# A change to a kernel

A Trainium2 kernel in Tile for eight cores. Each change is traced through the code before it is run; then its result is given, and at the end why.

## The inputs

From the reference program:

~~~python
D_MODEL = 1024
BATCH = 1
SEQ = 512
DEPTH = 2
CHUNK = 64
Q_BLOCK = 128
EPS = 1e-6
GLA_WIDTH = D_MODEL // 2
GLA_HEADS = 4
GLA_DK = GLA_WIDTH // 2 // GLA_HEADS
GLA_DV = GLA_WIDTH // GLA_HEADS
GLA_RANK = 16
GLA_TAU = 16.0
DIFF_WIDTH = D_MODEL - GLA_WIDTH
DIFF_HEADS = 4
DIFF_DH = DIFF_WIDTH // DIFF_HEADS // 2
DIFF_DV = 2 * DIFF_DH
D_FF = ((8 * D_MODEL // 3 + 127) // 128) * 128
CONV_W = 3
IN_SPLITS = (GLA_HEADS * GLA_DK, GLA_HEADS * GLA_DK, GLA_WIDTH, GLA_WIDTH, GLA_RANK,
             2 * DIFF_HEADS * DIFF_DH, 2 * DIFF_HEADS * DIFF_DH, DIFF_HEADS * DIFF_DV)
IN_COLS = sum(IN_SPLITS)
kernel_name = "hybrid_gla_diffattn_convffn_chunk_causal"
_drawn_inputs = setup_float32
def setup_float32(seed: int = 0) -> dict:
    key = jax.random.key(0)
    ks = jax.random.split(key, 20)
    f32 = jnp.float32
    nrm = lambda k, shape, s: jax.random.normal(k, shape, f32) * s
    res_scale = (2 * DEPTH) ** -0.5
    return {
        "x": jax.random.normal(ks[0], (BATCH, SEQ, D_MODEL), f32),
        "norm1_g": 1.0 + nrm(ks[1], (DEPTH, D_MODEL), 0.02),
        "w_in": nrm(ks[2], (DEPTH, D_MODEL, IN_COLS), D_MODEL ** -0.5),
        "gla_w_gk_up": nrm(ks[3], (DEPTH, GLA_RANK, GLA_HEADS * GLA_DK), GLA_RANK ** -0.5),
        "gla_b_gk": nrm(ks[4], (DEPTH, GLA_HEADS * GLA_DK), 0.1),
        "gla_norm_g": 1.0 + nrm(ks[5], (DEPTH, GLA_DV), 0.02),
        "diff_q_norm_g": 1.0 + nrm(ks[6], (DEPTH, DIFF_DH), 0.02),
        "diff_k_norm_g": 1.0 + nrm(ks[7], (DEPTH, DIFF_DH), 0.02),
        "diff_lam_q1": nrm(ks[8], (DEPTH, DIFF_DH), 0.1),
        "diff_lam_k1": nrm(ks[9], (DEPTH, DIFF_DH), 0.1),
        "diff_lam_q2": nrm(ks[10], (DEPTH, DIFF_DH), 0.1),
        "diff_lam_k2": nrm(ks[11], (DEPTH, DIFF_DH), 0.1),
        "diff_sub_g": 1.0 + nrm(ks[12], (DEPTH, DIFF_DV), 0.02),
        "w_out": nrm(ks[13], (DEPTH, D_MODEL, D_MODEL), D_MODEL ** -0.5 * res_scale),
        "norm2_g": 1.0 + nrm(ks[14], (DEPTH, D_MODEL), 0.02),
        "ffn_w_up": nrm(ks[15], (DEPTH, D_MODEL, 2 * D_FF), D_MODEL ** -0.5),
        "ffn_conv_w": nrm(ks[16], (DEPTH, CONV_W, 2 * D_FF), CONV_W ** -0.5),
        "ffn_conv_b": nrm(ks[17], (DEPTH, 2 * D_FF), 0.02),
        "ffn_w_down": nrm(ks[18], (DEPTH, D_FF, D_MODEL), D_FF ** -0.5 * res_scale),
    }
def setup_float32(seed=0):
    import zlib
    import numpy as np
    out = dict(_drawn_inputs(seed))
    spreads = {}
    factors = {'norm1_g': 3.041,
     'gla_b_gk': 4.268,
     'gla_norm_g': 8.0,
     'diff_q_norm_g': 7.536,
     'diff_k_norm_g': 7.431,
     'diff_lam_q1': 4.458,
     'diff_lam_q2': 3.177,
     'diff_lam_k2': 4.015,
     'diff_sub_g': 21.966,
     'norm2_g': 4.877,
     'ffn_conv_b': 4.993}
    for name, (base, spread) in spreads.items():
        noise = np.random.default_rng([zlib.crc32(name.encode()), seed]).standard_normal(out[name].shape)
        drawn = base * np.exp(spread * noise) if base else spread * noise
        out[name] = __import__('jax').numpy.asarray(drawn.astype(out[name].dtype))
    for name, factor in factors.items():
        out[name] = (out[name] * factor).astype(out[name].dtype)
    return out
def setup_inputs():
    return {k: jnp.asarray(v).astype(jnp.bfloat16) for k, v in setup_float32(0).items()}
~~~

## The kernel

This version passes the check below.

~~~python
import math
import numpy as np
import concourse.bass as bass
from concourse import mybir
from concourse.masks import make_identity
BF = mybir.dt.bfloat16
F16 = mybir.dt.float16
F32 = mybir.dt.float32
OP = mybir.AluOpType
AF = mybir.ActivationFunctionType
AX = mybir.AxisListType
CORES = ("core_a", "core_b", "hbm")
XS = 16.0
EPS = 1e-6
NEG = -1e30
T = 256
NB = (8, 8, 6)
def input_shard_spec():
    return {
        "x": (None, None, CORES),
        "norm1_g": (None, CORES),
        "norm2_g": (None, CORES),
        "w_out": (None, None, CORES),
        "ffn_w_down": (None, None, CORES),
    }
def kernel(tc, ins, outs):
    nc = tc.nc
    out = outs[0]
    pid = nc.partition_id()
    sel = pid // 4
    h = pid % 4
    from contextlib import ExitStack
    with ExitStack() as st:
        const = st.enter_context(tc.sbuf_pool(name="const", bufs=1))
        wts = st.enter_context(tc.sbuf_pool(name="wts", bufs=1))
        rx = st.enter_context(tc.sbuf_pool(name="rx", bufs=1))
        wk = st.enter_context(tc.sbuf_pool(name="wk", bufs=2))
        wf = st.enter_context(tc.sbuf_pool(name="wf", bufs=3))
        wk1 = st.enter_context(tc.sbuf_pool(name="wk1", bufs=1))
        pA = st.enter_context(tc.psum_pool(name="pA", bufs=6))
        pB = st.enter_context(tc.psum_pool(name="pB", bufs=2))
        def psA(shape, dt=F32):
            return pA.tile(shape, dt, name="psA", tag="A")
        def psB(shape, dt=F32):
            return pB.tile(shape, dt, name="psB", tag="B")
        K = tc.keep_in_program_order
        xin = const.tile([128, 4, 128], BF, name="xin")
        nc.sync.dma_start(out=xin[:], in_=ins["x"][0].rearrange("(p t) f -> p t f", t=4))
        rowsA = const.tile([4, 128], BF, name="rowsA")
        nc.scalar.dma_start(out=rowsA[0:2, :], in_=ins["norm1_g"][:, :])
        nc.scalar.dma_start(out=rowsA[2:4, :], in_=ins["norm2_g"][:, :])
        w0 = wts.tile([128, 8, 400], BF, name="win0")
        nc.scalar.dma_start(out=w0[:, :, 256:272], in_=ins["w_in"][0][:, 1536:1552].rearrange("(k p) n -> p k n", p=128))
        cnp = np.zeros((128, 130), np.float32)
        for a in range(128):
            for b in range(128):
                if a // 64 == b // 64 and a > b:
                    cnp[a, b] = 1.0 / 16
        cnp[:64, 128] = 1.0 / 16
        cnp[64:, 129] = 1.0 / 16
        ctab = nc.inline_tensor(cnp)
        c32 = const.tile([128, 130], F32, name="c32")
        wsrc = const.tile([128, 512], BF, name="wsrc")
        nc.vector.memset(wsrc[:], 1.0)
        idb = const.tile([128, 128], BF, name="idb")
        make_identity(nc, idb[:])
        def warm(n):
            pw = psB([128, 512])
            for _ in range(n):
                K(nc.tensor.matmul(pw[:], wsrc[:, 0:128], wsrc[:], start=True, stop=True))
        def dep(later, earlier, sync=False):
            tc.add_manual_dep(later.ins, earlier.ins.name, mybir.DependencyInfo(
                mybir.DependencyClass.Sync if sync else mybir.DependencyClass.NoSync,
                mybir.DependencyReason.DATA), reason="order")
        def load_win(l, after=None):
            w = w0 if l == 0 else wts.tile([128, 8, 400], BF, name=f"win{l}")
            src = ins["w_in"][l]
            o1 = h * 64 + sel * 1552 + sel * h * 64
            o2 = h * 64 + 256 + sel * (1616 - 256) + sel * h * 64
            o3 = 1024 + h * 128 + sel * 1040
            o4 = 512 + h * 128 + sel * 2064
            for d0, n, o in ((0, 64, o1), (64, 64, o2), (128, 128, o3), (272, 128, o4)):
                d = nc.sync.dma_start(out=w[:, :, d0:d0 + n],
                                      in_=src[:, bass.ds(o, n)].rearrange("(k p) n -> p k n", p=128))
                if after is not None:
                    dep(d, after, True)
            if l > 0:
                dep(nc.sync.dma_start(out=w[:, :, 256:272],
                                      in_=src[:, 1536:1552].rearrange("(k p) n -> p k n", p=128)), after, True)
            return w
        def load_rest(l, after):
            wu = wts.tile([128, 8, 704], BF, name=f"wu{l}")
            ds = []
            for hv in range(2):
                ds.append(nc.sync.dma_start(
                    out=wu[:, :, hv * 352:hv * 352 + 352],
                    in_=ins["ffn_w_up"][l][:, bass.ds(pid * 352 + hv * 2816, 352)].rearrange(
                        "(k p) n -> p k n", p=128)))
            wo = wts.tile([128, 8, 128], BF, name=f"wo{l}")
            ds.append(nc.sync.dma_start(out=wo[:], in_=ins["w_out"][l].rearrange("(p t) n -> p t n", t=8)))
            wd = []
            wdv = ins["ffn_w_down"][l].rearrange("(r q) n -> r q n", r=8)
            for i in range(3):
                t = wts.tile([128, NB[i], 128], BF, name=f"wd{l}{i}")
                ds.append(nc.sync.dma_start(out=t[:], in_=wdv[:, 128 * i:128 * i + 16 * NB[i], :].rearrange(
                    "r (a b) n -> r a (b n)", a=16)))
                wd.append(t)
            for d in ds:
                dep(d, after, True)
            return wo, wu, wd
        win = [load_win(0), None]
        rest = [None, None]
        rowsB = const.tile([8, 128], BF, name="rowsB")
        rowsC = const.tile([16, 352], BF, name="rowsC")
        lamv = const.tile([1, 4, 128], BF, name="lamv")
        wgk = const.tile([17, 2, 64], BF, name="wgk")
        def load_small():
            nc.sync.dma_start(out=c32[:], in_=ctab[:, :])
            nc.sync.dma_start(out=wgk[0:16, :, :],
                              in_=ins["gla_w_gk_up"][:, :, bass.ds(h * 64, 64)].rearrange("l r d -> r l d"))
            nc.sync.dma_start(out=wgk[16:17, :, :],
                              in_=ins["gla_b_gk"][:, bass.ds(h * 64, 64)].rearrange("(o l) d -> o l d", o=1))
            for k, nm in enumerate(("diff_lam_q1", "diff_lam_k1", "diff_lam_q2", "diff_lam_k2")):
                nc.sync.dma_start(out=lamv[0:1, k, :], in_=ins[nm][:, :].rearrange("(o l) d -> o (l d)", o=1))
            nc.sync.dma_start(out=rowsB[0:2, :], in_=ins["gla_norm_g"][:, :])
            nc.sync.dma_start(out=rowsB[2:4, :], in_=ins["diff_sub_g"][:, :])
            for j in range(2):
                nc.sync.dma_start(out=rowsB[4:6, 64 * j:64 * j + 64], in_=ins["diff_q_norm_g"][:, :])
                nc.sync.dma_start(out=rowsB[6:8, 64 * j:64 * j + 64], in_=ins["diff_k_norm_g"][:, :])
            cwv = ins["ffn_conv_w"][:, :, :].rearrange("l j (h n) -> (l j h) n", h=2)
            cbv = ins["ffn_conv_b"][:, :].rearrange("l (h n) -> (l h) n", h=2)
            nc.sync.dma_start(out=rowsC[0:12, :], in_=cwv[:, bass.ds(pid * 352, 352)])
            nc.sync.dma_start(out=rowsC[12:16, :], in_=cbv[:, bass.ds(pid * 352, 352)])
        eps = const.tile([128, 1], F32, name="eps")
        nc.vector.memset(eps[:], EPS)
        ln16 = const.tile([128, 1], F32, name="ln16")
        nc.vector.memset(ln16[:], math.log(XS))
        zero = const.tile([128, 1], F32, name="zero")
        nc.vector.memset(zero[:], 0.0)
        one = const.tile([128, 1], F32, name="one")
        nc.vector.memset(one[:], 1.0)
        onesq = wsrc[:, 0:128]
        onesb = wsrc[:, 0:1]
        ones8 = const.tile([8, 128], F32, name="ones8")
        nc.vector.memset(ones8[:], 1.0)
        id32t = const.tile([128, 128], F32, name="id32")
        nc.gpsimd.tensor_copy(id32t[:], idb[:])
        id32 = id32t[:]
        id16t = const.tile([128, 128], F16, name="id16")
        nc.gpsimd.tensor_copy(id16t[:], idb[:])
        id16 = id16t[:]
        cst16 = const.tile([128, 130], F16, name="cst16")
        tri = cst16[:, 0:128]
        ind = cst16[:, 128:130]
        mrow = const.tile([128, 128], BF, name="mrow")
        nc.gpsimd.memset(mrow[:], 0.0)
        nc.gpsimd.memset(mrow[:, 0:64], NEG)
        lowT = const.tile([17, 512], F16, name="lowT")
        nc.gpsimd.memset(lowT[:], 1.0)
        zS = const.tile([64, 128], F32, name="zS")
        nc.gpsimd.memset(zS[:], 0.0)
        urs = [[const.tile([128, 2 + 512], F16, name=f"ur{hv}{i}") for i in range(3)] for hv in range(2)]
        for hv in range(2):
            for i in range(3):
                nc.gpsimd.memset(urs[hv][i][:, 0:2], 0.0)
        colA = const.tile([128, 4], F32, name="colA")
        g1 = [colA[:, l:l + 1] for l in range(2)]
        g2 = [colA[:, 2 + l:3 + l] for l in range(2)]
        linit = [0.8 - 0.6 * math.exp(-0.3 * l) for l in range(2)]
        P = {}
        def prep_small(gate):
            colB = const.tile([128, 56], F32, name="colB")
            pt = psB([128, 56], BF)
            first_ = nc.tensor.transpose(pt[:, 0:8], rowsB[:], idb[0:8, 0:8])
            dep(first_, gate[0])
            for i in range(3):
                n = 16 * NB[i]
                nc.tensor.transpose(pt[0:n, 8 + 16 * i:24 + 16 * i], rowsC[:, 128 * i:128 * i + n], idb[0:16, 0:16])
            c_ = nc.vector.tensor_copy(colB[:, 0:40], pt[:, 0:40])
            dep(c_, gate[1])
            nc.vector.tensor_copy(colB[0:96, 40:56], pt[0:96, 40:56])
            glag = [colB[:, l:l + 1] for l in range(2)]
            gqk = const.tile([128, 2], F32, name="gqk")
            nc.vector.tensor_tensor(out=gqk[:], in0=colB[:, 4:6], in1=colB[:, 6:8], op=OP.mult)
            nc.vector.tensor_scalar(out=gqk[:], in0=gqk[:], scalar1=0.125, scalar2=None, op0=OP.mult)
            subg = const.tile([128, 2], F32, name="subg")
            for l in range(2):
                nc.vector.tensor_scalar(out=subg[:, l:l + 1], in0=colB[:, 2 + l:3 + l], scalar1=1.0 - linit[l],
                                        scalar2=None, op0=OP.mult)
            c_ = nc.vector.tensor_copy(cst16[:], c32[:])
            dep(c_, gate[1])
            P.update(colB=colB, glag=glag, gqk=gqk, subg=subg)
        def prep_lam(gate):
            lp = const.tile([1, 2, 128], F32, name="lp")
            for k in range(2):
                m_ = nc.vector.tensor_tensor(out=lp[:, k, :], in0=lamv[:, 2 * k, :], in1=lamv[:, 2 * k + 1, :], op=OP.mult)
                dep(m_, gate[1])
            ls = const.tile([1, 4], F32, name="ls")
            nc.vector.tensor_reduce(out=ls[:], in_=lp[:].rearrange("p k (l d) -> p (k l) d", l=2), axis=AX.X, op=OP.add)
            le = const.tile([1, 4], F32, name="le")
            nc.scalar.activation(out=le[:], in_=ls[:], func=AF.Exp)
            nl1 = const.tile([1, 2], F32, name="nl1")
            for l in range(2):
                nc.vector.tensor_scalar(out=nl1[:, l:l + 1], in0=le[:, 2 + l:3 + l], scalar1=le[:, l:l + 1],
                                        scalar2=-linit[l], op0=OP.subtract, op1=OP.add)
            pt = psB([128, 2])
            nc.tensor.matmul(pt[:], ones8[0:1, :], nl1[:], start=True, stop=True)
            nlam = const.tile([128, 2], F32, name="nlam")
            nc.vector.tensor_copy(nlam[:], pt[:])
            P.update(nlam=nlam)
        def conv_cols(l, hv, i):
            colB = P["colB"]
            base = 8 + 16 * i
            c = [colB[:, base + l * 6 + j * 2 + hv:base + l * 6 + j * 2 + hv + 1] for j in range(3)]
            return c, colB[:, base + 12 + l * 2 + hv:base + 12 + l * 2 + hv + 1]
        hT = [[rx.tile([128, 8, T], F16, name=f"hT{e}_{f}") for f in range(2)] for e in range(2)] * 2
        ssg = [[rx.tile([8, T], F32, name=f"ssg{e}_{f}") for f in range(2)] for e in range(4)]
        oT = [[rx.tile([128, 8, T], F16, name=f"oT{f}") for f in range(2)]] * 2
        aT = [[[rx.tile([128, NB[i], T], F16, name=f"aT{f}_{i}") for i in range(3)] for f in range(2)]] * 2
        fin = [rx.tile([128, 2, 8, 128], BF, name=f"fin{f}") for f in range(2)]
        every = [t[:] for e in range(2) for t in hT[e]] + [t[:] for e in range(4) for t in ssg[e]]
        every += [t[:] for t in oT[0]]
        every += [t[:] for f in range(2) for t in aT[0][f]]
        every += [t[:, tt, :, :] for t in fin for tt in range(2)]
        NS = 8 + 8 + 4 + 12 + 4
        cc = st.enter_context(tc.collective(replica_groups=[list(range(8))], shared_outs=every, sems=NS))
        semi = iter(range(NS))
        def gather(dst, src, pat):
            s = cc.sems[next(semi)]
            sz = dict(a=16) if "(a b)" in pat else None
            inc = cc.remote_dma_broadcast_einops(dst, src, remote_sem=s, repeat=pat, sizes=sz)
            trig = cc.last_trigger
            cc.wait_inc(s, inc, acquire=[dst])
            return trig
        xT = [wk.tile([128, T], F32, name=f"xT{f}") for f in range(2)]
        def send_ss(e, f, sq):
            ps = psB([1, T])
            K(nc.tensor.matmul(ps[:], onesb, sq[:], start=True, stop=True))
            ss = wk.tile([1, T], F32, name="ss")
            nc.vector.tensor_copy(ss[:], ps[:])
            return gather(ssg[e][f][:], ss[:], "R p f -> S (R p) f")
        def square(x):
            sq = wk.tile([128, T], BF, name="sq")
            nc.scalar.activation(out=sq[:], in_=x[:], func=AF.Square)
            return sq
        warm(7)
        pt = psB([128, 4, 128], BF)
        for t in range(4):
            K(nc.tensor.transpose(pt[:, t, :], xin[:, t, :], idb[:]))
        pg = psB([128, 4], BF)
        K(nc.tensor.transpose(pg[:], rowsA[:], idb[0:4, 0:4]))
        nc.vector.tensor_scalar(out=colA[:], in0=pg[:], scalar1=1.0 / XS, scalar2=None, op0=OP.mult)
        sqs = []
        for f in range(2):
            nc.vector.tensor_copy(xT[f][:].rearrange("p (q t) -> p t q", t=4), pt[:, :, 64 * f:64 * f + 64])
            xg = wk.tile([128, T], F16, name="xg")
            nc.vector.tensor_scalar(out=xg[:], in0=xT[f][:], scalar1=g1[0], scalar2=None, op0=OP.mult)
            gather(hT[0][f][:], xg[:], "R p f -> S p R f")
            sqs.append(square(xT[f]))
        warm(5)
        for f in range(2):
            gate = send_ss(0, f, sqs[f])
        warm(10)
        load_small()
        def rstd(dst, src, n, bias=None):
            nc.scalar.activation(out=dst, in_=src, func=AF.Ln, scale=1.0 / n, bias=eps[0:dst.shape[0], :])
            return nc.scalar.activation(out=dst, in_=dst, func=AF.Exp, scale=-0.5,
                                 bias=(bias if bias is not None else zero)[0:dst.shape[0], :])
        xgo = [None, None]
        def prescale(f, gcol):
            xgo[f] = wk.tile([128, T], F32, name=f"xgo{f}")
            nc.vector.tensor_scalar(out=xgo[f][:], in0=xT[f][:], scalar1=gcol, scalar2=None, op0=OP.mult)
        for f in range(2):
            prescale(f, g2[0])
        def residual(e, f, ps, gcol, gnext, last=False):
            xn = wk.tile([128, T], F32, name=f"xT{f}")
            if not last:
                xg = wk.tile([128, T], F16, name="xg")
                nc.vector.scalar_tensor_tensor(out=xg[:], in0=ps[:], scalar=gcol, in1=xgo[f][:], op0=OP.mult, op1=OP.add)
                gather(hT[e][f][:], xg[:], "R p f -> S p R f")
            nc.vector.tensor_tensor(out=xn[:], in0=ps[:], in1=xT[f][:], op=OP.add)
            xT[f] = xn
            if not last:
                sq = square(xn)
                if gnext is not None:
                    prescale(f, gnext)
                return sq
        lastsilu = None
        for l in range(2):
            e1, e2 = 2 * l, 2 * l + 1
            w = win[l]
            rest[l] = load_rest(l, gate)
            if l == 0:
                win[1] = load_win(1, gate)
            wo, wu, wd = rest[l]
            pre = nc.scalar.preload_act_table_set("natural_log_exp_and_others")
            if lastsilu is not None:
                dep(pre, lastsilu)
            qT32 = wk1.tile([128, 4, 128], F32, name="qT32")
            kT32 = wk1.tile([128, 4, 128], F32, name="kT32")
            A32 = wk1.tile([128, 4, 256], F32, name="A32")
            LV = wk1.tile([128, 4, 144], F16, name="LV")
            opay = [wk.tile([128, T], F16, name=f"opay{f}") for f in range(2)]
            rs = wk.tile([128, 4], F32, name="rs")
            qks = [None] * 4
            rc = wk1.tile([128, 4, 128], F32, name="rc")
            q16 = wk1.tile([128, 4, 64], F16, name="q16")
            def trans(t):
                pq = psB([128, 2, 128])
                for c in range(2):
                    K(nc.tensor.transpose(pq[:, c, :], qks[t][:, c, :], id32))
                nc.scalar.activation(out=qT32[:, t, :], in_=pq[:, 0, :], func=AF.Copy, scale=P["gqk"][:, l:l + 1])
                nc.vector.tensor_copy(kT32[:, t, :], pq[:, 1, :])
            for t in range(4):
                f, tt = t // 2, t % 2
                ps = psA([128, 400])
                for k in range(8):
                    lm = K(nc.tensor.matmul(ps[:], hT[e1][f][:, k, tt * 128:tt * 128 + 128], w[:, k, :],
                                            start=k == 0, stop=k == 7))
                if tt == 0:
                    pss = psB([128, 2])
                    for t2 in range(2):
                        K(nc.tensor.matmul(pss[:, t2:t2 + 1], ssg[e1][f][:, t2 * 128:t2 * 128 + 128], ones8[:, 0:1],
                                           start=True, stop=True))
                    a_ = rstd(rs[:, 2 * f:2 * f + 2], pss[:], 1024, ln16)
                    dep(a_, pre)
                ev = nc.vector.tensor_scalar(out=A32[:, t, :], in0=ps[:, 0:256], scalar1=rs[:, t:t + 1],
                                             scalar2=None, op0=OP.mult)
                sq = wk.tile([128, 4, 64], F32, name="qksq")
                nc.scalar.activation(out=sq[:].rearrange("p g d -> p (g d)"), in_=ps[:, 0:256], func=AF.Square,
                                     scale=rs[:, t:t + 1])
                s4 = wk.tile([128, 4], F32, name="s4")
                nc.vector.tensor_reduce(out=s4[:], in_=sq[:], axis=AX.X, op=OP.add)
                rstd(s4[:], s4[:], 64)
                nc.scalar.activation(out=LV[:, t, :], in_=ps[:, 256:400], func=AF.Copy, scale=rs[:, t:t + 1])
                qk = wk.tile([128, 2, 128], F32, name="qk")
                nc.vector.tensor_tensor(out=qk[:].rearrange("p c (j d) -> p (c j) d", d=64),
                                        in0=A32[:, t, :].rearrange("p (g d) -> p g d", d=64),
                                        in1=s4[:].unsqueeze(2).to_broadcast([128, 4, 64]), op=OP.mult)
                qks[t] = qk
                nc.gpsimd.tensor_scalar(out=rc[:, t, :], in0=A32[:, t, 128:256], scalar1=-40.0, scalar2=None, op0=OP.max)
                nc.gpsimd.tensor_scalar(out=q16[:, t, :], in0=A32[:, t, 0:64], scalar1=0.125, scalar2=1.0, op0=OP.mult,
                                        op1=OP.mult)
                if t == 2 and l == 0:
                    prep_small((lm, ev))
            trans(0)
            warm(2)
            trans(1)
            if l == 0:
                prep_lam((lm, ev))
            warm(3)
            trans(2)
            warm(3)
            trans(3)
            glag, gqk, subg, nlam = P["glag"], P["gqk"], P["subg"], P["nlam"]
            with tc.If(pid < 4) as arm:
                pl = psB([16, 4, 128], F16)
                for t in range(4):
                    K(nc.tensor.transpose(pl[:, t, :], LV[:, t, 0:16], id16))
                K(nc.scalar.activation(out=rc[:], in_=rc[:], func=AF.Exp, scale=-1.0))
                K(nc.vector.tensor_copy(lowT[0:16, :], pl[:].rearrange("p t c -> p (t c)")))
                pq = psB([64, 4, 128], F16)
                for t in range(4):
                    K(nc.tensor.transpose(pq[:, t, :], q16[:, t, :], id16))
                z = psA([128, 4, 64])
                for t in range(4):
                    K(nc.tensor.matmul(z[:, t, :], lowT[:, t * 128:t * 128 + 128], wgk[:, l, :], start=True, stop=True))
                qT = wk1.tile([64, 4, 128], F16, name="qT")
                K(nc.vector.tensor_copy(qT[:], pq[:]))
                zf = z[:].rearrange("p t d -> p (t d)")
                az = wk1.tile([128, 256], F32, name="az")
                K(nc.scalar.activation(out=az[:], in_=zf, func=AF.Abs))
                K(nc.scalar.activation(out=az[:], in_=az[:], func=AF.Exp, scale=-1.0))
                K(nc.scalar.activation(out=az[:], in_=az[:], func=AF.Ln, bias=one[:]))
                K(nc.scalar.activation(out=rc[:], in_=rc[:], func=AF.Ln, bias=one[:]))
                la = wk1.tile([128, 256], F16, name="la")
                K(nc.vector.scalar_tensor_tensor(out=la[:], in0=zf, scalar=0.0, in1=az[:], op0=OP.min, op1=OP.subtract))
                sf = psA([128, 256])
                K(nc.tensor.matmul(sf[:], tri, la[:], start=True, stop=True))
                td = psB([64, 8])
                for t in range(4):
                    K(nc.tensor.matmul(td[:, 2 * t:2 * t + 2], la[:, t * 64:t * 64 + 64], ind, start=True, stop=True))
                es = wk1.tile([128, 4, 64], F32, name="es")
                K(nc.scalar.activation(out=es[:].rearrange("p t d -> p (t d)"), in_=sf[:], func=AF.Exp))
                dec = wk1.tile([64, 8], F32, name="dec")
                K(nc.scalar.activation(out=dec[:], in_=td[:], func=AF.Exp))
                kd = wk1.tile([128, 4, 64], F16, name="kd")
                K(nc.vector.tensor_tensor(out=kd[:], in0=A32[:, :, 64:128], in1=es[:], op=OP.mult))
                K(nc.scalar.activation(out=rc[:], in_=rc[:], func=AF.Exp, scale=-1.0))
                sr = wk1.tile([128, 4, 128], F32, name="sr")
                nc.gpsimd.tensor_tensor(out=sr[:], in0=rc[:], in1=A32[:, :, 128:256], op=OP.mult)
                Sall = wk1.tile([64, 8, 128], F32, name="Sall")
                S16s = [wk1.tile([64, 2, 128], F16, name=f"S16{i}") for i in range(4)]
                pof = [psA([128, 2, 128]) for f in range(2)]
                kvc = [psA([64, 4, 128]) for c in range(2)]
                for t in range(4):
                    for c in range(2):
                        K(nc.tensor.matmul(kvc[c][:, t, :], kd[64 * c:64 * c + 64, t, :],
                                           LV[64 * c:64 * c + 64, t, 16:144], start=True, stop=True))
                osq = [wk.tile([128, 2, 128], F32, name="osqg") for f in range(2)]
                oss = [wk.tile([128, 2], F32, name="oss") for f in range(2)]
                def step(t):
                    for n in (2 * t, 2 * t + 1):
                        K(nc.vector.scalar_tensor_tensor(out=Sall[:, n, :], in0=zS[:] if n == 0 else Sall[:, n - 1, :],
                                                         scalar=dec[:, n:n + 1], in1=kvc[n % 2][:, n // 2, :],
                                                         op0=OP.mult, op1=OP.add))
                    K(nc.scalar.activation(out=S16s[t][:], in_=Sall[:, 2 * t:2 * t + 2, :], func=AF.Copy))
                    for c in range(2):
                        K(nc.tensor.matmul(pof[t // 2][64 * c:64 * c + 64, t % 2, :], qT[:, t, 64 * c:64 * c + 64],
                                           S16s[t][:, c, :], start=True, stop=True))
                def fin_a(f):
                    K(nc.scalar.activation(out=osq[f][:], in_=pof[f][:], func=AF.Square))
                def fin_b(f):
                    K(nc.vector.tensor_reduce(out=oss[f][:], in_=osq[f][:], axis=AX.X, op=OP.add))
                    K(nc.scalar.activation(out=oss[f][:], in_=oss[f][:], func=AF.Ln, scale=1.0 / 128, bias=eps[:]))
                    K(nc.scalar.activation(out=oss[f][:], in_=oss[f][:], func=AF.Exp, scale=-0.5, bias=zero[:]))
                def fin_c(f):
                    on = wk.tile([128, 2, 128], F16, name="on")
                    pt = psB([128, 2, 128], F16)
                    for tt in range(2):
                        K(nc.vector.scalar_tensor_tensor(out=on[:, tt, :], in0=pof[f][:, tt, :],
                                                         scalar=oss[f][:, tt:tt + 1], in1=sr[:, 2 * f + tt, :],
                                                         op0=OP.mult, op1=OP.mult))
                        K(nc.tensor.transpose(pt[:, tt, :], on[:, tt, :], id16))
                    K(nc.vector.tensor_scalar(out=opay[f][:], in0=pt[:].rearrange("p t c -> p (t c)"),
                                              scalar1=glag[l], scalar2=None, op0=OP.mult))
                step(0)
                step(1)
                fin_a(0)
                step(2)
                fin_b(0)
                step(3)
                fin_a(1)
                fin_c(0)
                fin_b(1)
                fin_c(1)
            with arm.Else():
                pof = [psB([128, 2, 128]) for f in range(2)]
                sv = {}
                pt_ = [[wk1.tile([128, (i + 1) * 128], F16, name=f"p{i}{j}") for j in range(2)] for i in range(4)]
                lsum = [wk1.tile([128, 2], F32, name=f"lsum{i}") for i in range(4)]
                nm = [[wk1.tile([128, 1], F32, name=f"nm{i}{j}") for j in range(2)] for i in range(4)]
                dd = [[wk1.tile([128, 128], F16, name=f"d{i}{j}") for j in range(2)] for i in range(4)]
                ats = [wk1.tile([128, (i + 1) * 128], F16, name=f"at{i}") for i in range(3)]
                at3 = [wk1.tile([128, 256], F16, name=f"at3{c}") for c in range(2)]
                ro = [wk.tile([128, T], F32, name="ro") for f in range(2)]
                def scores(i):
                    n = (i + 1) * 128
                    sv[i] = [psA([128, n])[:] for j in range(2)]
                    js = [slice(64 * j, 64 * j + 64) for j in range(2)]
                    kt = kT32[:].rearrange("p t c -> p (t c)")
                    for j in range(2):
                        K(nc.tensor.matmul(sv[i][j][:, 0:n - 64], qT32[js[j], i, :], kt[js[j], 0:n - 64],
                                           start=True, stop=True))
                    for j in range(2):
                        K(nc.tensor.matmul(sv[i][j][:, n - 64:n], qT32[js[j], i, :], kt[js[j], n - 64:n],
                                           start=True, stop=False))
                    for j in range(2):
                        K(nc.tensor.matmul(sv[i][j][:, n - 64:n], mrow[64 * j:64 * j + 1, :],
                                           wsrc[64 * j:64 * j + 1, 0:64], start=False, stop=True))
                def rowmax(i):
                    for j in range(2):
                        K(nc.vector.tensor_reduce(out=nm[i][j][:], in_=sv[i][j], axis=AX.X, op=OP.max, negate=True))
                def expo(i):
                    for j in range(2):
                        K(nc.scalar.activation(out=pt_[i][j][:], in_=sv[i][j], func=AF.Exp, bias=nm[i][j][:],
                                               accum_out=lsum[i][:, j:j + 1]))
                def diags(i):
                    K(nc.vector.reciprocal(out=lsum[i][:], in_=lsum[i][:]))
                    if i < 3:
                        nc.gpsimd.tensor_scalar(out=dd[i][0][:], in0=id16, scalar1=lsum[i][:, 0:1], scalar2=1.0,
                                                op0=OP.mult, op1=OP.mult)
                    else:
                        K(nc.vector.tensor_scalar(out=dd[i][0][:], in0=id16, scalar1=lsum[i][:, 0:1], scalar2=None,
                                                  op0=OP.mult))
                    K(nc.vector.tensor_scalar(out=dd[i][1][:], in0=id16, scalar1=lsum[i][:, 1:2],
                                              scalar2=nlam[:, l:l + 1], op0=OP.mult, op1=OP.mult))
                pas = {}
                def mix(i):
                    pas[i] = [psA([128, 256]) for c in range(2)] if i == 3 else [psA([128, 512])]
                    for kb in range(i + 1):
                        pa, c = (pas[i][kb // 2], kb % 2) if i == 3 else (pas[i][0], kb)
                        for j in range(2):
                            K(nc.tensor.matmul(pa[:, c * 128:c * 128 + 128], pt_[i][j][:, kb * 128:kb * 128 + 128],
                                               dd[i][j][:], start=j == 0, stop=j == 1))
                def evac(i):
                    if i < 3:
                        K(nc.scalar.activation(out=ats[i][:], in_=pas[i][0][:, 0:(i + 1) * 128], func=AF.Copy))
                    else:
                        K(nc.vector.tensor_copy(at3[0][:], pas[3][0][:]))
                        K(nc.scalar.activation(out=at3[1][:], in_=pas[3][1][:], func=AF.Copy))
                def av(i):
                    for kb in range(i + 1):
                        a = at3[kb // 2][:, kb % 2 * 128:kb % 2 * 128 + 128] if i == 3 else \
                            ats[i][:, kb * 128:kb * 128 + 128]
                        K(nc.tensor.matmul(pof[i // 2][:, i % 2, :], LV[:, kb, 16:144], a, start=kb == 0, stop=kb == i))
                pov = [p[:].rearrange("p t c -> p (t c)") for p in pof]
                osq = [wk.tile([128, T], BF, name="osq") for f in range(2)]
                def fin_a(f):
                    K(nc.scalar.activation(out=osq[f][:], in_=pov[f], func=AF.Square))
                    pr = psA([128, T])
                    K(nc.tensor.matmul(pr[:], onesq, osq[f][:], start=True, stop=True))
                    return pr
                def fin_b(f, pr):
                    K(nc.scalar.activation(out=ro[f][:], in_=pr[:], func=AF.Ln, scale=1.0 / 128, bias=eps[:]))
                    K(nc.scalar.activation(out=ro[f][:], in_=ro[f][:], func=AF.Exp, scale=-0.5, bias=zero[:]))
                    K(nc.vector.scalar_tensor_tensor(out=opay[f][:], in0=pov[f], scalar=subg[:, l:l + 1],
                                                     in1=ro[f][:], op0=OP.mult, op1=OP.mult))
                scores(0)
                scores(1)
                scores(2)
                rowmax(0)
                expo(0)
                rowmax(1)
                expo(1)
                diags(0)
                rowmax(2)
                mix(0)
                scores(3)
                evac(0)
                expo(2)
                diags(1)
                av(0)
                mix(1)
                rowmax(3)
                evac(1)
                av(1)
                expo(3)
                diags(2)
                mix(2)
                pr0 = fin_a(0)
                evac(2)
                diags(3)
                av(2)
                mix(3)
                fin_b(0, pr0)
                evac(3)
                av(3)
                fin_b(1, fin_a(1))
            for f in range(2):
                gather(oT[l][f][:], opay[f][:], "R (a b) f -> S (R a) b f")
            for f in range(2):
                ps = psA([128, T])
                for k in range(8):
                    nc.tensor.matmul(ps[:], wo[:, k, :], oT[l][f][:, k, :], start=k == 0, stop=k == 7)
                send_ss(e2, f, residual(e2, f, ps, g2[l], g1[1] if l == 0 else None))
            ur = [[urs[hv][i] for i in range(3)] for hv in range(2)]
            rsbs = [None, None]
            def rstd_x2(f):
                ps = psB([128, T])
                K(nc.tensor.matmul(ps[:], ones8[:], ssg[e2][f][:], start=True, stop=True))
                rsb = wk.tile([128, T], F32, name=f"rsb{f}")
                r = rstd(rsb[:], ps[:], 1024, ln16)
                rsbs[f] = rsb
                return r
            lastr = None
            for f in range(2):
                for i in range(3):
                    M = 16 * NB[i]
                    pss = []
                    for hv in range(2):
                        ps = psA([128, T])
                        for k in range(8):
                            K(nc.tensor.matmul(ps[0:M, :], wu[:, k, hv * 352 + 128 * i:hv * 352 + 128 * i + M],
                                               hT[e2][f][:, k, :], start=k == 0, stop=k == 7))
                        pss.append(ps)
                        if f == 0 and i == 0 and hv == 0:
                            rstd_x2(0)
                    if f == 0 and i == 0:
                        lastr = rstd_x2(1)
                    ys = []
                    for hv in range(2):
                        ps = pss[hv]
                        u = ur[hv][i]
                        b0 = 2 + f * T
                        cw, cb = conv_cols(l, hv, i)
                        nc.vector.tensor_tensor(out=u[0:M, b0:b0 + T], in0=ps[0:M, :], in1=rsbs[f][0:M, :], op=OP.mult)
                        y = wf.tile([128, T], F16, name=f"y{hv}")
                        nc.scalar.activation(out=y[0:M, :], in_=u[0:M, b0:b0 + T], func=AF.Identity, scale=cw[2][0:M],
                                             bias=cb[0:M])
                        t1 = wf.tile([128, T], F16, name=f"t1{hv}")
                        nc.scalar.activation(out=t1[0:M, :], in_=u[0:M, b0 - 1:b0 - 1 + T], func=AF.Copy,
                                             scale=cw[1][0:M])
                        y2 = wf.tile([128, T], F16, name=f"y2{hv}")
                        nc.vector.tensor_scalar(out=y2[0:M, :], in0=u[0:M, b0 - 2:b0 - 2 + T], scalar1=cw[0][0:M],
                                                scalar2=None, op0=OP.mult)
                        nc.vector.tensor_tensor(out=y2[0:M, :], in0=y2[0:M, :], in1=y[0:M, :], op=OP.add)
                        nc.vector.tensor_tensor(out=y2[0:M, :], in0=y2[0:M, :], in1=t1[0:M, :], op=OP.add)
                        if hv == 0:
                            sg = wf.tile([128, T], F16, name="sg")
                            lastsilu = nc.scalar.activation(out=sg[0:M, :], in_=y2[0:M, :], func=AF.Silu)
                            dep(lastsilu, lastr)
                            ys.append(sg)
                        else:
                            ys.append(y2)
                    ap = wk.tile([128, T], F16, name=f"ap{i}")
                    nc.vector.tensor_tensor(out=ap[0:M, :], in0=ys[0][0:M, :], in1=ys[1][0:M, :], op=OP.mult)
                    gather(aT[l][f][i][:], ap[0:M, :], "R (a b) f -> S (R a) b f")
            if l == 0:
                sqn = [None, None]
                for f in range(2):
                    ps = psA([128, T])
                    for t in range(22):
                        i, b = (t // 8, t % 8)
                        if f == 1 and t == 16:
                            send_ss(2, 0, sqn[0])
                        K(nc.tensor.matmul(ps[:], wd[i][:, b, :], aT[l][f][i][:, b, :], start=t == 0, stop=t == 21))
                    sqn[f] = residual(2, f, ps, g1[1], g2[1])
                gate = send_ss(2, 1, sqn[1])
            else:
                xtok = []
                for f in range(2):
                    pt = psB([128, 2, 128])
                    for t in range(2):
                        nc.tensor.transpose(pt[:, t, :], xT[f][:, t * 128:t * 128 + 128], id32)
                    xk = wk.tile([128, 2, 128], F32, name=f"xT{f}")
                    nc.vector.tensor_copy(xk[:], pt[:])
                    xtok.append(xk)
                for f in range(2):
                    for tt in range(2):
                        ps = psA([128, 128])
                        for t in range(22):
                            i, b = (t // 8, t % 8)
                            K(nc.tensor.matmul(ps[:], aT[l][f][i][:, b, tt * 128:tt * 128 + 128], wd[i][:, b, :],
                                               start=t == 0, stop=t == 21))
                        fo = wf.tile([128, 128], BF, name="fo")
                        nc.vector.tensor_tensor(out=fo[:], in0=ps[:], in1=xtok[f][:, tt, :], op=OP.add)
                        gather(fin[f][:, tt, :, :], fo[:], "R p f -> S p R f")
                        t0 = f * T + tt * 128
                        nc.sync.dma_start(out=out[0, t0:t0 + 128, :], in_=fin[f][:, tt, :, :].rearrange("p r c -> p (r c)"))
~~~

## The check

Each version is built for the chip and then run in the instruction-level simulator with its race detector on. The run must end, and the outputs must be finite and agree with the reference within bounds. A version can fail by a data race, a semaphore race, a deadlock, NaN or inf, wrong values, a read of memory that it has not written, or a refusal by the build. The simulator fills memory that was never written with NaN and refuses most reads of bytes that still belong to an earlier tile. Tile gives a tile its slot at its first write; tiles of one tag take their slots in the order in which the code first writes them, while other ready work may be reordered; a deadlock over slots is found when the kernel is built. The race detector takes semaphore waits and drains, with what follows from them, as order. Queue order serves between TensorE's matmuls and transposes, except in the row-tile case below; on another engine it does not order a compute instruction's write after an earlier compute instruction's read, whatever the distance. It also counts as data races, when nothing orders them, two engines on one PSUM bank and 32-partition quadrant, reads included; two matmuls from different row tiles of one tiling mode into one bank and quadrant; and two Pool instructions in which different Q7 cores both read or both write the same 16 partitions, the cores being counted from each operand's start partition. A wait on an engine's compute instruction covers its earlier compute instructions. Most reads of SBUF or PSUM bytes last written under another tensor's name are refused, padding included.

## Change 1, to the kernel above

~~~diff
--- before.py
+++ after.py
@@ -51,6 +51,9 @@
         nc.scalar.dma_start(out=rowsA[2:4, :], in_=ins["norm2_g"][:, :])
         w0 = wts.tile([128, 8, 400], BF, name="win0")
         nc.scalar.dma_start(out=w0[:, :, 256:272], in_=ins["w_in"][0][:, 1536:1552].rearrange("(k p) n -> p k n", p=128))
+        lamv = const.tile([1, 4, 128], BF, name="lamv")
+        for k, nm in enumerate(("diff_lam_q1", "diff_lam_k1", "diff_lam_q2", "diff_lam_k2")):
+            nc.scalar.dma_start(out=lamv[0:1, k, :], in_=ins[nm][:, :].rearrange("(o l) d -> o (l d)", o=1))
         cnp = np.zeros((128, 130), np.float32)
         for a in range(128):
             for b in range(128):
@@ -88,6 +91,10 @@
                 dep(nc.sync.dma_start(out=w[:, :, 256:272],
                                       in_=src[:, 1536:1552].rearrange("(k p) n -> p k n", p=128)), after, True)
             return w
+        pend = {}
+        def win_gate(g):
+            for d in pend[1]:
+                dep(d, g, True)
         def load_rest(l, after):
             wu = wts.tile([128, 8, 704], BF, name=f"wu{l}")
             ds = []
@@ -106,27 +113,26 @@
                     "r (a b) n -> r a (b n)", a=16)))
                 wd.append(t)
             for d in ds:
-                dep(d, after, True)
+                if after is not None:
+                    dep(d, after, True)
+            pend[l] = ds
             return wo, wu, wd
         win = [load_win(0), None]
         rest = [None, None]
         rowsB = const.tile([8, 128], BF, name="rowsB")
         rowsC = const.tile([16, 352], BF, name="rowsC")
-        lamv = const.tile([1, 4, 128], BF, name="lamv")
         wgk = const.tile([17, 2, 64], BF, name="wgk")
         def load_small():
+            nc.sync.dma_start(out=rowsB[0:2, :], in_=ins["gla_norm_g"][:, :])
+            nc.sync.dma_start(out=rowsB[2:4, :], in_=ins["diff_sub_g"][:, :])
+            for r, nm in ((4, "diff_q_norm_g"), (6, "diff_k_norm_g")):
+                nc.sync.dma_start(out=rowsB[r:r + 2, :].rearrange("p (j d) -> p j d", j=2),
+                                  in_=ins[nm][:, :].unsqueeze(1).to_broadcast([2, 2, 64]))
             nc.sync.dma_start(out=c32[:], in_=ctab[:, :])
             nc.sync.dma_start(out=wgk[0:16, :, :],
                               in_=ins["gla_w_gk_up"][:, :, bass.ds(h * 64, 64)].rearrange("l r d -> r l d"))
             nc.sync.dma_start(out=wgk[16:17, :, :],
                               in_=ins["gla_b_gk"][:, bass.ds(h * 64, 64)].rearrange("(o l) d -> o l d", o=1))
-            for k, nm in enumerate(("diff_lam_q1", "diff_lam_k1", "diff_lam_q2", "diff_lam_k2")):
-                nc.sync.dma_start(out=lamv[0:1, k, :], in_=ins[nm][:, :].rearrange("(o l) d -> o (l d)", o=1))
-            nc.sync.dma_start(out=rowsB[0:2, :], in_=ins["gla_norm_g"][:, :])
-            nc.sync.dma_start(out=rowsB[2:4, :], in_=ins["diff_sub_g"][:, :])
-            for j in range(2):
-                nc.sync.dma_start(out=rowsB[4:6, 64 * j:64 * j + 64], in_=ins["diff_q_norm_g"][:, :])
-                nc.sync.dma_start(out=rowsB[6:8, 64 * j:64 * j + 64], in_=ins["diff_k_norm_g"][:, :])
             cwv = ins["ffn_conv_w"][:, :, :].rearrange("l j (h n) -> (l j h) n", h=2)
             cbv = ins["ffn_conv_b"][:, :].rearrange("l (h n) -> (l h) n", h=2)
             nc.sync.dma_start(out=rowsC[0:12, :], in_=cwv[:, bass.ds(pid * 352, 352)])
@@ -289,7 +295,9 @@
         for l in range(2):
             e1, e2 = 2 * l, 2 * l + 1
             w = win[l]
-            rest[l] = load_rest(l, gate)
+            if l == 0:
+                rest[0] = load_rest(0, gate)
+                rest[1] = load_rest(1, None)
             if l == 0:
                 win[1] = load_win(1, gate)
             wo, wu, wd = rest[l]
@@ -311,19 +319,27 @@
                     K(nc.tensor.transpose(pq[:, c, :], qks[t][:, c, :], id32))
                 nc.scalar.activation(out=qT32[:, t, :], in_=pq[:, 0, :], func=AF.Copy, scale=P["gqk"][:, l:l + 1])
                 nc.vector.tensor_copy(kT32[:, t, :], pq[:, 1, :])
+            pps = []
             for t in range(4):
                 f, tt = t // 2, t % 2
                 ps = psA([128, 400])
+                pps.append(ps)
                 for k in range(8):
                     lm = K(nc.tensor.matmul(ps[:], hT[e1][f][:, k, tt * 128:tt * 128 + 128], w[:, k, :],
                                             start=k == 0, stop=k == 7))
-                if tt == 0:
+                if t == 0 and l == 1:
+                    gate = send_ss(2, 1, sqn[1])
+                    win_gate(gate)
+                if tt == 1:
                     pss = psB([128, 2])
                     for t2 in range(2):
                         K(nc.tensor.matmul(pss[:, t2:t2 + 1], ssg[e1][f][:, t2 * 128:t2 * 128 + 128], ones8[:, 0:1],
                                            start=True, stop=True))
                     a_ = rstd(rs[:, 2 * f:2 * f + 2], pss[:], 1024, ln16)
                     dep(a_, pre)
+            for t in range(4):
+                f, tt = t // 2, t % 2
+                ps = pps[t]
                 ev = nc.vector.tensor_scalar(out=A32[:, t, :], in0=ps[:, 0:256], scalar1=rs[:, t:t + 1],
                                              scalar2=None, op0=OP.mult)
                 sq = wk.tile([128, 4, 64], F32, name="qksq")
@@ -338,20 +354,18 @@
                                         in0=A32[:, t, :].rearrange("p (g d) -> p g d", d=64),
                                         in1=s4[:].unsqueeze(2).to_broadcast([128, 4, 64]), op=OP.mult)
                 qks[t] = qk
-                nc.gpsimd.tensor_scalar(out=rc[:, t, :], in0=A32[:, t, 128:256], scalar1=-40.0, scalar2=None, op0=OP.max)
-                nc.gpsimd.tensor_scalar(out=q16[:, t, :], in0=A32[:, t, 0:64], scalar1=0.125, scalar2=1.0, op0=OP.mult,
+                r_ = nc.gpsimd.tensor_scalar(out=rc[:, t, :], in0=A32[:, t, 128:256], scalar1=-40.0, scalar2=None,
+                                             op0=OP.max)
+                dep(r_, gate)
+                r_ = nc.gpsimd.tensor_scalar(out=q16[:, t, :], in0=A32[:, t, 0:64], scalar1=0.125, scalar2=1.0, op0=OP.mult,
                                         op1=OP.mult)
+                dep(r_, gate)
                 if t == 2 and l == 0:
                     prep_small((lm, ev))
-            trans(0)
-            warm(2)
-            trans(1)
             if l == 0:
                 prep_lam((lm, ev))
-            warm(3)
-            trans(2)
-            warm(3)
-            trans(3)
+            for t in range(4):
+                trans(t)
             glag, gqk, subg, nlam = P["glag"], P["gqk"], P["subg"], P["nlam"]
             with tc.If(pid < 4) as arm:
                 pl = psB([16, 4, 128], F16)
@@ -576,16 +590,24 @@
                         cw, cb = conv_cols(l, hv, i)
                         nc.vector.tensor_tensor(out=u[0:M, b0:b0 + T], in0=ps[0:M, :], in1=rsbs[f][0:M, :], op=OP.mult)
                         y = wf.tile([128, T], F16, name=f"y{hv}")
-                        nc.scalar.activation(out=y[0:M, :], in_=u[0:M, b0:b0 + T], func=AF.Identity, scale=cw[2][0:M],
-                                             bias=cb[0:M])
+                        if i < 2:
+                            nc.scalar.activation(out=y[0:M, :], in_=u[0:M, b0:b0 + T], func=AF.Identity,
+                                                 scale=cw[2][0:M], bias=cb[0:M])
+                        else:
+                            nc.vector.tensor_scalar(out=y[0:M, :], in0=u[0:M, b0:b0 + T], scalar1=cw[2][0:M],
+                                                    scalar2=cb[0:M], op0=OP.mult, op1=OP.add)
                         t1 = wf.tile([128, T], F16, name=f"t1{hv}")
                         nc.scalar.activation(out=t1[0:M, :], in_=u[0:M, b0 - 1:b0 - 1 + T], func=AF.Copy,
                                              scale=cw[1][0:M])
                         y2 = wf.tile([128, T], F16, name=f"y2{hv}")
-                        nc.vector.tensor_scalar(out=y2[0:M, :], in0=u[0:M, b0 - 2:b0 - 2 + T], scalar1=cw[0][0:M],
-                                                scalar2=None, op0=OP.mult)
+                        if i < 2:
+                            nc.gpsimd.tensor_scalar(out=y2[0:M, :], in0=u[0:M, b0 - 2:b0 - 2 + T], scalar1=cw[0][0:M],
+                                                    scalar2=1.0, op0=OP.mult, op1=OP.mult)
+                        else:
+                            nc.vector.tensor_scalar(out=y2[0:M, :], in0=u[0:M, b0 - 2:b0 - 2 + T], scalar1=cw[0][0:M],
+                                                    scalar2=None, op0=OP.mult)
+                        nc.vector.tensor_tensor(out=y[0:M, :], in0=y[0:M, :], in1=t1[0:M, :], op=OP.add)
                         nc.vector.tensor_tensor(out=y2[0:M, :], in0=y2[0:M, :], in1=y[0:M, :], op=OP.add)
-                        nc.vector.tensor_tensor(out=y2[0:M, :], in0=y2[0:M, :], in1=t1[0:M, :], op=OP.add)
                         if hv == 0:
                             sg = wf.tile([128, T], F16, name="sg")
                             lastsilu = nc.scalar.activation(out=sg[0:M, :], in_=y2[0:M, :], func=AF.Silu)
@@ -606,7 +628,6 @@
                             send_ss(2, 0, sqn[0])
                         K(nc.tensor.matmul(ps[:], wd[i][:, b, :], aT[l][f][i][:, b, :], start=t == 0, stop=t == 21))
                     sqn[f] = residual(2, f, ps, g1[1], g2[1])
-                gate = send_ss(2, 1, sqn[1])
             else:
                 xtok = []
                 for f in range(2):
@@ -616,15 +637,24 @@
                     xk = wk.tile([128, 2, 128], F32, name=f"xT{f}")
                     nc.vector.tensor_copy(xk[:], pt[:])
                     xtok.append(xk)
-                for f in range(2):
+                def down(f, tt, ps, ks):
+                    for t in ks:
+                        i, b = (t // 8, t % 8)
+                        K(nc.tensor.matmul(ps[:], aT[l][f][i][:, b, tt * 128:tt * 128 + 128], wd[i][:, b, :],
+                                           start=t == 0, stop=t == 21))
+                def store(f, tt, ps):
+                    fo = wf.tile([128, 128], BF, name="fo")
+                    nc.vector.tensor_tensor(out=fo[:], in0=ps[:], in1=xtok[f][:, tt, :], op=OP.add)
+                    gather(fin[f][:, tt, :, :], fo[:], "R p f -> S p R f")
+                    t0 = f * T + tt * 128
+                    nc.sync.dma_start(out=out[0, t0:t0 + 128, :], in_=fin[f][:, tt, :, :].rearrange("p r c -> p (r c)"))
+                pd = [[psA([128, 128]) for tt in range(2)] for f in range(2)]
+                for tt in range(2):
+                    down(0, tt, pd[0][tt], range(22))
+                    store(0, tt, pd[0][tt])
+                for ks in (range(8), range(8, 16)):
                     for tt in range(2):
-                        ps = psA([128, 128])
-                        for t in range(22):
-                            i, b = (t // 8, t % 8)
-                            K(nc.tensor.matmul(ps[:], aT[l][f][i][:, b, tt * 128:tt * 128 + 128], wd[i][:, b, :],
-                                               start=t == 0, stop=t == 21))
-                        fo = wf.tile([128, 128], BF, name="fo")
-                        nc.vector.tensor_tensor(out=fo[:], in0=ps[:], in1=xtok[f][:, tt, :], op=OP.add)
-                        gather(fin[f][:, tt, :, :], fo[:], "R p f -> S p R f")
-                        t0 = f * T + tt * 128
-                        nc.sync.dma_start(out=out[0, t0:t0 + 128, :], in_=fin[f][:, tt, :, :].rearrange("p r c -> p (r c)"))
+                        down(1, tt, pd[1][tt], ks)
+                for tt in range(2):
+                    down(1, tt, pd[1][tt], range(16, 22))
+                    store(1, tt, pd[1][tt])
~~~

### Trace

1. Hunks in order.
- `lamv` moves up, and its four loads go to the scalar queue.
- `pend` and `win_gate` are new; `load_rest` skips its edge when `after` is None.
- `load_small` loads `rowsB` first, the q and k norm rows by a broadcast source.
- `rest[1]` is now loaded at l == 0, ungated there.
- The projection loop is split: four `psA` tiles are kept in `pps`, `send_ss(2, 1, …)` moves into layer 1, and `pss` comes at tt == 1.
- The Pool ops on `rc` and `q16` get edges to `gate`.
- `prep_lam` goes before `trans`, and three `warm` calls go.
- The FFN conv moves work between Scalar, Pool and Vector and regroups its sum.
- The last down projection uses four `psA` tiles with interleaved groups.

2. `lamv`. Does any read precede its writes? The tile is `[1, 4, 128]`, each k writes 128 elements, and the four loads precede `prep_lam`. The name is unchanged and the old declaration is removed. Plain loads are legal on the scalar queue. Closed.

3. `rowsB`. The destination `rowsB[r:r + 2, :]`, viewed as `p j d`, is [2, 2, 64]; only dim 0 steps partitions. The source repeats each row with step 0. The Trainium skill's DMA page forbids a repeated destination element but allows a repeated source. Rows 0-1, 2-3, 4-5 and 6-7 are all written, so the `[8, 128]` transpose reads no unwritten byte.

4. `rest[1]`. `load_rest(1, None)` traces six DMAs in layer 0, and `win_gate(gate)` later makes each depend on the trigger of `send_ss(2, 1)`. Is there a cycle? That trigger needs `sqn[1]`, which needs the layer-0 down projection and so `wo0`, `wu0` and `wd0*`. Nothing before it reads `wo1`, `wu1` or `wd1*`; the first reader is layer 1's w_out matmul. The names carry l, so slots are not shared with layer 0.

The DMAs are traced ahead of `load_win(1, gate)` on the sync queue, and also ahead of layer 0's `tc.If`. If the queue were fixed in trace order, `win1` would stand behind DMAs that wait for the trigger. Even so, the trigger comes after t = 0's matmuls in the kept PE order, and those read `win1`: that would be a deadlock. However, the queue order is chosen from ready work, and the six DMAs are not ready until the trigger is placed, so `win1` goes first. An If is scheduled as one unit, which does not bar outside work from landing after it. No cycle is in the graph itself; whether the scheduler accepts an edge from earlier-traced to later-traced work across an If is not shown by the printed lines. This stays the main uncertainty.

5. PSUM in the projection. Tile [128, 400] fp32 is 1600 bytes, one bank. `pA` has six slots and `pps` takes four. In layer 1 the two layer-0 down tiles may still hold the other two, and `residual` releases them without any of `pps`. Matmuls t = 0…3 therefore all get slots. The evacuations precede the arms' `psA` tiles in trace order, so those wait only on finished reads.

6. `psB`, two slots, layer 0 order: pss0, pss1, prep_small, prep_lam, then trans 0…3. `qk` has two slots, so qk(2) needs `trans(0)` to finish. Does `trans(0)` wait on qk(2)? It follows prep_lam's tile, whose products follow `ev`, that of t = 3. `ev(3)` needs `pps[3]` and `rs`, not `qk`. `s4(3)` needs `s4(1)`, read by qk(1), which is free to run. prep_small waits on `lm` (t = 3) and `ev(2)`, also free of `qk`. So prep_lam completes, `trans(0)` runs, and qk(2) follows. No loop forms.
Layer 1 order is send_ss, pss0, pss1, trans 0…3, with the same freedom.

7. Moved `send_ss`. Could cores wait on each other? PE order in layer 1: t = 0 (`hT[2][0]`), the ones matmul, t = 1, pss0 (`ssg[2][0]`), t = 2 and 3 (`hT[2][1]`), pss1 (`ssg[2][1]`). Every core sends `hT[2][0]`, `hT[2][1]` and `ssg[2][0]` in layer 0. Its `ssg[2][1]` send needs only t = 0 in PE order, before any wait for the peers' `ssg[2][1]`. All cores take the semaphores in the same order; the number of gathers is 36: 8 hT, 8 ssg, 4 oT, 12 aT, 4 fin, equal to `NS`.
The `sq` tag has two slots, holding sqn[0] and sqn[1]; the next `square` is after layer 1's w_out, so sqn[1] survives.

8. Reused remote buffers. `hT[0]` is rewritten for e = 2 only after peers' oT and later payloads, which follow their layer-0 projection reads. Layer 1's aT[f] needs all peers' hT[2] and hT[3], sent after their layer-0 down reads. `ssg` has four separate sets, so the later send overwrites nothing read earlier.

9. `dep(r_, gate)`. In layer 0 `gate` is the ss trigger of f = 1; in layer 1 it is reassigned at t == 0, before the second loop. Neither trigger needs `rc` or `q16`. The edges only add order.

10. Removed `warm` calls wrote scratch PSUM that nothing read; no data wait leaves with them.

11. FFN. For i < 2, M = 128: Pool multiplies SBUF `u` by a `[P, 1]` fp32 column and 1.0, the operand form already used for `dd`. No operand is in PSUM, and every start partition is 0, so each Q7 core keeps its own 16 partitions. For i = 2, M = 96: Vector takes two pointer scalars, both fp32 and so of the same dtype, as the Trainium skill's Vector page requires of a pair.
`y` is written, then `y += t1`, then `y2 += y`; rows 0:M are written in each. The sum is the same three taps and bias, with a different fp16 rounding order. Could Pool read `u` before Vector writes it, or Vector rewrite `u` in layer 1 too soon? Both are tracked tile accesses on different engines, so waits are generated. At f = 0 the halo reads the zeroed columns 0:2; at f = 1 it reads columns 256:258.

12. Last projection. `pd` is four `psA` tiles, each padded to a bank, first written in order 00, 01, 10, 11, as requested. For f = 1, tt 0 and 1 alternate over 0-7 and 8-15, then 16-21. Can one start flag clear the other group's bits? The PSUM page confines the clear to one 2 KiB bank, and these are two banks. start falls only at t = 0 and stop at t = 21; all 22 terms run once. `store` reads `pd[f][tt]` after its last matmul; `fo` has three slots and is freed by its gather. Stores still follow `gather`'s acquire.

13. Weighing. No race, unwritten read, illegal operand or wrong index was found. The riskiest new access is the `wu1`/`wo1`/`wd1` loads gated by a later trigger; it closes because no producer of `send_ss(2, 1, sqn[1])` reads those tiles and unready DMAs do not hold back `win1`. The forecast is a pass; if it fails, a deadlock over that backward edge is the likeliest way.

Verdict before the run: it passes the check (chance of passing: 71 in 100).

### Result

The version deadlocked.

~~~text
concourse.bass_interp.DeadlockException: Deadlock detected!
Core 0, ins I-299, InstDMACopy from kernel.py::102 deadlocked waiting for instruction I-1136, InstRemoteDMABroadcastHostgenTriggerAnt from kernel.py::237 to complete in instruction I-299
Core 0, ins I-300, InstDMACopy from kernel.py::102 deadlocked waiting for instruction I-1136, InstRemoteDMABroadcastHostgenTriggerAnt from kernel.py::237 to complete in instruction I-300
Core 0, ins I-300, InstDMACopy from kernel.py::102 deadlocked waiting for instruction I-299, InstDMACopy from kernel.py::102 to start in instruction I-300
Core 0, ins I-302, InstDMACopy from kernel.py::107 deadlocked waiting for instruction I-1136, InstRemoteDMABroadcastHostgenTriggerAnt from kernel.py::237 to complete in instruction I-302
Core 0, ins I-304, InstDMACopy from kernel.py::112 deadlocked waiting for instruction I-1136, InstRemoteDMABroadcastHostgenTriggerAnt from kernel.py::237 to complete in instruction I-304
Core 0, ins I-306, InstDMACopy from kernel.py::112 deadlocked waiting for instruction I-1136, InstRemoteDMABroadcastHostgenTriggerAnt from kernel.py::237 to complete in instruction I-306
Core 0, ins I-310, InstDMACopy from kernel.py::86 deadlocked waiting for instruction I-300, InstDMACopy from kernel.py::102 to start in instruction I-310
Core 0, ins I-311, InstDMACopy from kernel.py::86 deadlocked waiting for instruction I-310, InstDMACopy from kernel.py::86 to start in instruction I-311
Core 0, ins I-31
~~~

## Why change 1 failed

Another version passed the same check. Against the failing version:

~~~diff
--- before.py
+++ after.py
@@ -91,10 +91,6 @@
                 dep(nc.sync.dma_start(out=w[:, :, 256:272],
                                       in_=src[:, 1536:1552].rearrange("(k p) n -> p k n", p=128)), after, True)
             return w
-        pend = {}
-        def win_gate(g):
-            for d in pend[1]:
-                dep(d, g, True)
         def load_rest(l, after):
             wu = wts.tile([128, 8, 704], BF, name=f"wu{l}")
             ds = []
@@ -113,9 +109,7 @@
                     "r (a b) n -> r a (b n)", a=16)))
                 wd.append(t)
             for d in ds:
-                if after is not None:
-                    dep(d, after, True)
-            pend[l] = ds
+                dep(d, after, True)
             return wo, wu, wd
         win = [load_win(0), None]
         rest = [None, None]
@@ -297,10 +291,8 @@
             w = win[l]
             if l == 0:
                 rest[0] = load_rest(0, gate)
-                rest[1] = load_rest(1, None)
             if l == 0:
                 win[1] = load_win(1, gate)
-            wo, wu, wd = rest[l]
             pre = nc.scalar.preload_act_table_set("natural_log_exp_and_others")
             if lastsilu is not None:
                 dep(pre, lastsilu)
@@ -329,7 +321,7 @@
                                             start=k == 0, stop=k == 7))
                 if t == 0 and l == 1:
                     gate = send_ss(2, 1, sqn[1])
-                    win_gate(gate)
+                    rest[1] = load_rest(1, gate)
                 if tt == 1:
                     pss = psB([128, 2])
                     for t2 in range(2):
@@ -366,6 +358,7 @@
                 prep_lam((lm, ev))
             for t in range(4):
                 trans(t)
+            wo, wu, wd = rest[l]
             glag, gqk, subg, nlam = P["glag"], P["gqk"], P["subg"], P["nlam"]
             with tc.If(pid < 4) as arm:
                 pl = psB([16, 4, 128], F16)
~~~

The call `rest[1] = load_rest(1, None)` is traced just before `win[1] = load_win(1, gate)`, both on the sync queue. Later `win_gate(gate)` makes all six layer-1 weight loads wait for the trigger of `send_ss(2, 1, sqn[1])`, likely I-1136.

The message shows I-299, I-300, I-302, I-304 and I-306 waiting for I-1136 to complete. It also shows I-300 waiting for I-299 to start, I-310 for I-300 and I-311 for I-310. Every printed start link joins loads whose source is sliced with `bass.ds`, so such loads keep their traced order; the rule comes from the message, and its reach beyond these loads is an inference. I-310 and I-311 are likely the first layer-1 `load_win` transfers.

The code closes the ring, whose last links the cut message does not print. The trigger needs `ss`, which follows the ones matmul. `K(...)` holds that matmul behind the t = 0 projection, and the projection reads `w = win[1]`.

The repair drops `pend` and `win_gate` and calls `load_rest(1, gate)` after the send, so the `win1` loads stand ahead of the gated ones. This removes the ring and cures the fault. Unpacking `rest[l]` later only follows from that move. In the kernel before the change, layer 1's `load_rest(l, gate)` came after the `win1` loads and after its gate.

On a chip. The build stops while the instructions are being ordered, so no program exists and nothing reaches a chip.

The trace in hindsight. Step 4 went wrong. It traced the right ring: the six loads ahead of `load_win(1, gate)`, and the trigger behind the t = 0 matmuls that read `win1`. It then dismissed the ring with "the queue order is chosen from ready work, and the six DMAs are not ready until the trigger is placed, so `win1` goes first". The check does say that other ready work may be reordered, but no printed line or skill page extends that to these loads with register offsets on one queue, and "No cycle is in the graph itself" was false: the message prints the start links.

The doubt it kept was half right: the edge from earlier-traced to later-traced work is in the ring, and step 13 rightly named a deadlock over it as the likeliest failure, but nothing in the message involves the If. Step 13 repeated the unsupported claim as its closing reason. The printed code already showed the signs: both `load_rest` and `load_win` slice with `bass.ds` on `nc.sync`, `load_rest(1, None)` comes first, and `win_gate` alone adds edges to instructions traced far later.

To carry over. When a change adds a dependency from an already traced DMA to a much later instruction, list the register-offset DMAs traced after it on the same queue, and check whether the later instruction needs any of them.
